# A change to a kernel

A Trainium2 kernel in raw Bass. Each change is traced through the code before it is run; then its result is given, and at the end why.

## The inputs

From the reference program:

~~~python
D_MODEL = 1024
BATCH = 1
SEQ = 512
DEPTH = 2
HEAD_DIM = 64
N_HEADS_SB = 4
N_HEADS_FOX = 4
DIL_PATTERNS = ((128, 1), (512, 4), (2048, 16))
N_HEADS_PER_DIL = 4
N_HEADS_DIL = N_HEADS_PER_DIL * len(DIL_PATTERNS)
N_HEADS_MEM = 4
N_MEM = 256
N_BRANCH = 4
Q_BLOCK = 128
ROPE_THETA = 10000.0
EPS = 1e-6
NEG_BIG = -1e4
W_SB = N_HEADS_SB * HEAD_DIM
W_FOX = N_HEADS_FOX * HEAD_DIM
W_DILQKV = N_HEADS_DIL * HEAD_DIM
W_DIL = N_HEADS_PER_DIL * HEAD_DIM
W_MEM = N_HEADS_MEM * HEAD_DIM
IN_SPLITS = (W_SB,) * 4 + (W_FOX,) * 4 + (N_HEADS_FOX,) + (W_DILQKV,) * 3 + (W_DIL, W_MEM, W_MEM, N_BRANCH * D_MODEL)
D_IN = 4 * W_SB + 4 * W_FOX + N_HEADS_FOX + 3 * W_DILQKV + W_DIL + 2 * W_MEM + N_BRANCH * D_MODEL
kernel_name = 'hybrid_sb_fox_dilated_mem_gated'
F32 = jnp.float32
_drawn_inputs = setup_inputs
def setup_inputs(seed: int = 0) -> dict:
    key = jax.random.key(seed)
    ks = jax.random.split(key, 13)
    def nrm(k, shape, fan_in):
        return jax.random.normal(k, shape, F32) * fan_in ** -0.5
    return {
        'x': jax.random.normal(ks[0], (BATCH, SEQ, D_MODEL), F32),
        'mem': jax.random.normal(ks[1], (BATCH, N_MEM, D_MODEL), F32),
        'ln_gain': 1.0 + 0.02 * jax.random.normal(ks[2], (DEPTH, D_MODEL), F32),
        'mem_ln_gain': 1.0 + 0.02 * jax.random.normal(ks[3], (DEPTH, D_MODEL), F32),
        'qk_gain': 1.0 + 0.02 * jax.random.normal(ks[4], (DEPTH, 6, HEAD_DIM), F32),
        'w_in': nrm(ks[5], (DEPTH, D_MODEL, D_IN), D_MODEL),
        'b_forget': jax.random.uniform(ks[6], (DEPTH, N_HEADS_FOX), F32, 2.0, 6.0),
        'w_mem_kv': nrm(ks[7], (DEPTH, D_MODEL, 2 * W_MEM), D_MODEL),
        'w_br_sb': nrm(ks[8], (DEPTH, W_SB, D_MODEL), W_SB),
        'w_br_fox': nrm(ks[9], (DEPTH, W_FOX, D_MODEL), W_FOX),
        'w_br_dil': nrm(ks[10], (DEPTH, W_DIL, D_MODEL), W_DIL),
        'w_br_mem': nrm(ks[11], (DEPTH, W_MEM, D_MODEL), W_MEM),
        'w_out': nrm(ks[12], (DEPTH, D_MODEL, D_MODEL), D_MODEL),
    }
def setup_inputs(seed=0):
    import zlib
    import numpy as np
    out = dict(_drawn_inputs(seed))
    spreads = {}
    factors = {'ln_gain': 5.208, 'mem_ln_gain': 8.0, 'qk_gain': 8.0}
    for name, (base, spread) in spreads.items():
        noise = np.random.default_rng([zlib.crc32(name.encode()), seed]).standard_normal(out[name].shape)
        drawn = base * np.exp(spread * noise) if base else spread * noise
        out[name] = __import__('jax').numpy.asarray(drawn.astype(out[name].dtype))
    for name, factor in factors.items():
        out[name] = (out[name] * factor).astype(out[name].dtype)
    return out
~~~

## The kernel

This version passes the check below. Parts that the changes do not touch are left out, as marked.

~~~python
from contextlib import ExitStack
import concourse.bass as bass
import numpy as np
from concourse import mybir
P = 128
D = 1024
S = 512
MEM = 256
DEPTH = 2
KT = D // P
HALF = KT // 2
TT = S // P
HD = 64
NH = 4
NG = 3
STRIDE = 4
ROPE_THETA = 10000.0
EPS = 1e-6
NEG = -1e30
EXP_CAP = 1e19
F_LOW = 32
BY_CLASS = 64
RAW_SLOTS = 4
SPLIT_SLOTS = 4
EARLY = SPLIT_SLOTS - 1
P_SLOTS = 3
ROOM_AT_END = 4
ROOM = 5
CONST_LOADS = 4 + 2 * DEPTH
F32 = mybir.dt.float32
F32R = mybir.dt.float32r
ALU = mybir.AluOpType
ACT = mybir.ActivationFunctionType
AX = mybir.AxisListType
DIL, SB, MM, FOX = "dil", "sb", "mem", "fox"
BRANCHES = (DIL, SB, MM, FOX)
W = NH * HD
COLS = {
# ... lines 39 to 44 left out
D_IN = GATE0 + 4 * D
GATE_ORDER = {SB: 0, FOX: 1, DIL: 2, MM: 3}
GAIN = {(FOX, "q"): 0, (FOX, "k"): 1, (DIL, "q"): 2, (DIL, "k"): 3, (MM, "q"): 4, (MM, "k"): 5}
OUT_BANK = (0, 1, 2, 0)
DIL_CHUNKS = 4
BLOCKS = {MM: (((0, 0, 2), (1, 2 * P, 2)), ((2, 0, 2), (3, 2 * P, 2))),
          FOX: (((3, 0, 4),), ((2, 0, 3), (0, 3 * P, 1)), ((1, 0, 2),))}
class Tile:
    def __init__(self, kind, branch, idx):
        self.kind, self.branch, self.idx = kind, branch, idx
        self.items = []
        self.n = 0
        self.width = MEM if kind in ("mk", "mv") else S
    @property
    def normed(self):
        return self.kind == "mk" or (self.kind in "qk" and self.branch != SB)
    @property
    def rope(self):
        return self.kind in "qk" and self.branch == DIL
    @property
    def raw(self):
        return self.kind not in ("g", "y", "o")
    @property
    def of_h(self):
        return self.kind not in ("mk", "mv", "y", "o")
def plan_layer():
    steps, tiles, stream = [], [], []
    def add(kind, *args):
        steps.append((kind, *args))
    def source(t):
        if t.kind in ("mk", "mv"):
            return [("kv", h, (t.idx + 2 * (t.kind == "mv")) * P) for h in range(2)]
        if t.kind == "g":
            return [("in", h, GATE0 + GATE_ORDER[t.branch] * D + t.idx * P) for h in range(2)]
        if t.kind == "y":
            return [(t.branch, 0, t.idx * P)]
        if t.kind == "o":
            return [("out", h, t.idx * P) for h in range(2)]
        return [("in", h, COLS[t.branch][t.kind] + t.idx * P) for h in range(2)]
    def source_tiles(item):
        return 2 if stream[item][0] in BRANCHES else HALF
    def new(kind, branch=None, idx=0):
        return new_together((kind, branch, idx))[0]
    def new_together(*names):
        group = [Tile(*name) for name in names]
        for t in group:
            t.n = len(tiles)
            tiles.append(t)
        for half in zip(*map(source, group)):
            for t, s in zip(group, half):
                t.items.append(len(stream))
                stream.append(s)
        return group
    def row_scores(p):
        return [[("row", DIL, 2 * p + e, c + i) for i in range(2) for e in range(2)] for c in range(0, DIL_CHUNKS, 2)]
    def room():
        return [("room",)]
    def stick_breaking():
        order = [(p, j) for p in range(2) for j in reversed(range(TT))]
        def both(kind, s):
            return [(kind, *order[s], e) for e in range(2)]
        split = []
# ... lines 107 to 125 left out
    def dilated():
        b = DIL
        order = [(p, c) for p in range(2) for c in range(DIL_CHUNKS)]
        later = []
        for s in range(len(order) + 1):
# ... lines 131 to 134 left out
            for e in range(2):
                for _ in range(min(2, len(later)) if e else 0):
                    yield [later.pop(0)]
                if s >= 1:
                    p, c = order[s - 1]
                    h = 2 * p + e
                    unit.append(("pv", b, h, c))
                yield unit
                unit = []
                if s == 0 and e == 0:
                    yield from [room()] * 2
                if s == 0 or c < DIL_CHUNKS - 1:
                    continue
                yield [("fin", b, h)]
                later += [("inv", b, h), ("room",), ("fin2", b, h)]
                if e:
                    later += [("pair", b, p), ("og", b, p)]
        yield from ([step] for step in later)
    def by_rows():
        order = [(b, p, i) for b in (MM, FOX) for p in range(2) for i in range(len(BLOCKS[b]))]
        def both(kind, s):
            return [(kind, *order[s], e) for e in range(2)]
        split = []
        for s in range(len(order) + 1):
            yield (both("rs", s) if s < len(order) else []) + (both("rt", s - 1) if s else [])
            if s < len(order):
                yield both("rd", s)
            if s == 1:
                yield from [room()] * 2
            if s:
                b, p, i = order[s - 1]
                last = i == len(BLOCKS[b]) - 1
                yield both("rv", s - 1) + split + ([("pair", b, p)] if last else [])
                split = [("og", b, p)] if last else []
        yield split
    waiting = {2: [], 3: [], 4: [], 5: []}
    def dense(group, others=(), lag=1, together=()):
        others = list(others)
        weight = sum(map(len, others))
        places = sum(source_tiles(n) for t in group for n in t.items)
        done = given = 0
        order = [(t, h, i) for h in range(2) for i in range(HALF) for t in together]
        order += [(t, h, i) for t in group if t not in together for h, item in enumerate(t.items) for i in range(source_tiles(item))]
        for t, h, i in order:
            item = t.items[h]
            if i == 0:
                add("split", item + SPLIT_SLOTS - 1)
            add("mm", t, h, i)
            done += 1
            while given * places < weight * done:
                unit = others.pop(0)
                steps.extend(unit)
                given += len(unit)
            if i < source_tiles(item) - 1:
                continue
            if h == 0:
                for r in waiting[2]:
                    if r.normed and ("low", r) not in steps[-200:]:
                        add("low", r)
                for r in waiting[5]:
                    add("post5", r)
                waiting[5] = []
                while waiting[2] and len(waiting[2]) >= max(lag, 1 + waiting[2][0].normed) and not (waiting[3] and waiting[3][-1].rope and waiting[2][0].rope):
                    waiting[3].append(waiting[2].pop(0))
                    add("post2", waiting[3][-1])
            if h == len(t.items) - 1:
                add("post1", t)
                for r in waiting[3]:
                    add("post3", r)
                for r in waiting[4]:
                    add("post4", r)
                waiting[5] = waiting[4]
                waiting[4] = [r for r in waiting[3] if r.rope]
                waiting[3] = []
                waiting[2].append(t)
    def pair_of(kind, b):
        return [new(kind, b, i) for i in range(2)]
    def named(*names):
        return [new(kind, MM if kind[0] == "m" else DIL, i) for kind, i in names]
    first = new_together(("q", DIL, 0), ("k", DIL, 0))
    dense(first + named(("q", 2), ("k", 2), ("q", 4), ("k", 4), ("q", 1), ("k", 1)),
          [room()] * 3 + [[("x_sum",)]] + [room()] * 2 + [[("mem_square",)]] + [room()] * 2 + [[("mem_rest",)]] + [room()] * 2 + [[("mem_sum",)]] + [room()], lag=2, together=first)
    dense(named(("v", 0), ("q", 3), ("k", 3), ("v", 2), ("q", 5), ("k", 5), ("v", 4)),
          [room()] * 2 + [unit for c in range(4) for unit in
                          ([("mem_high", c)] + ([("mem_low", c - 1)] if c else []), room())] + [[("mem_low", 3)], room()], lag=2)
    dense(named(("v", 1), ("mk", 0), ("v", 3), ("mk", 1), ("v", 5), ("z", 0), ("mv", 0), ("z", 1), ("mv", 1)),
          [room()] * 2 + row_scores(0) + [room()] * 6 + row_scores(1) + [room()] * 3 + [[("max", DIL)]] + [room()] * 4, lag=2)
    dense([new(kind, SB, i) for i in range(2) for kind in "qkv"] + [new("f", FOX)] + pair_of("z", SB)
# ... lines 223 to 236 left out
    def __init__(self, sem, keys):
        self.sem = sem
        self.n = {k: i + 1 for i, k in enumerate(keys)}
        assert len(self.n) == len(keys)
    def of(self, key, ago=0):
        return self.sem, self.n[key] + (Signal.now - ago) * len(self.n)
    def before(self, key):
        n = self.of(key)[1] - 1
        return (self.sem, n) if n else None
class Ring:
    def __init__(self, n, users):
        self.n, self.users = n, users
        self.at = {u[0]: i for i, u in enumerate(users)}
    def slot(self, user):
        return (self.at[user] + Signal.now * len(self.users)) % self.n
    def before(self, user):
        i = self.at[user] - self.n
        if i >= 0:
            return self.users[i][1].of(self.users[i][2])
        return self.users[i][1].of(self.users[i][2], ago=1) if Signal.now else None
# ... lines 257 to 268 left out
    square = np.stack([np.broadcast_to(a, (P, P)).astype(np.float32) for a in pack], 1)
# ... lines 270 to 274 left out
    return dict(square=square, pick=pick, rope=rope.astype(np.float32))
IDENT, ONES, HEADSUM, LATER, EARLIER, M_CAUSAL, M_STRICT, M_BAND, M_COMB_T, M_COMB = range(10)
def build(nc, x_in, mem_in_dram, ln_gain, mem_ln_gain, qk_gain, w_in, b_forget, w_mem_kv, w_br, w_out,
# ... lines 278 to 282 left out
    x_dram = nc.dram_tensor("x_scratch", (P, KT * S), F32, kind="Internal").ap()
    ctx = ExitStack()
    with ctx:
        def sb(name, shape, dt=F32):
            return ctx.enter_context(nc.sbuf_tensor(name, shape, dt))
        def bank(name):
            return ctx.enter_context(nc.psum_tensor(name, [P, 512], F32))
        def sem(name):
            return ctx.enter_context(nc.semaphore(name))
# ... lines 292 to 303 left out
        mem_rstd_row = sb("mem_rstd_row", [P, MEM])
        silu_z = sb("silu_z", [P, 2, 2, S])
        raw = sb("raw", [P, 2, S])
        sig = sb("sig", [P, 2, S])
        probs = sb("probs", [P, P_SLOTS, S])
        square = sb("square", [P, 2, S])
        normed = sb("normed", [P, S])
        turned = sb("turned", [P, S])
        x_rstd_row = sb("x_rstd_row", [P, S])
        inv_den = sb("inv_den", [P, S])
        o_norm = sb("o_norm", [P, S])
# ... lines 315 to 323 left out
        eps, one, qk_g = small[:, 0:1], small[:, 1:2], small[:, 2:2 + DEPTH * 6]
        ones = one.to_broadcast((P, P))
        xT = v_dil[:, 0:KT * S].rearrange("p (k s) -> p k s", k=KT)
# ... lines 327 to 337 left out
        og = {
            DIL: ([og_dil_hi[:, a, :] for a in range(2)], [og_dil_lo[:, a, :] for a in range(2)]),
            SB: ([dq_hi[:, 2 + a, :] for a in range(2)], [dq_lo[:, 2 + a, :] for a in range(2)]),
            MM: ([dq_hi[:, 4 + a, :] for a in range(2)], [dq_lo[:, 4 + a, :] for a in range(2)]),
            FOX: ([dk_hi[:, 2 + a, :] for a in range(2)], [dk_lo[:, 2 + a, :] for a in range(2)]),
        }
        m_hi = [dk_hi[:, i, :] for i in (0, 1, 4, 5)] + [t[:, i, :] for t in (dq_hi, sq_hi) for i in (0, 1)]
        m_lo = [dk_lo[:, i, :] for i in (0, 1, 4, 5)] + [t[:, i, :] for t in (dq_lo, sq_lo) for i in (0, 1)]
        sbz = [v_dil[:, i * S:(i + 1) * S] for i in range(4)]
        sbt = [v_dil[:, (4 + i) * S:(5 + i) * S] for i in range(2)]
        sbs = [v_dil[:, (6 + i) * S:(7 + i) * S] for i in range(2)]
        normed_of = [normed[:, :], o_norm[:, :]]
        turned_of = [turned[:, :], inv_den[:, :]]
        acc = [inv_den, o_norm]
        turned_probs = [inv_den[:, :], v_dil[:, KT * S:(KT + 1) * S]]
        row_den = forget_col
        gated = [probs[:, i, :] for i in range(2)]
        mem_part = lambda c, k: slice(c % 2 * S + k * MEM, c % 2 * S + (k + 1) * MEM)
        rc = lambda c: rconst[:, c if c == IDENT else c - 1, :]
        f = lambda ap: ap.bitcast(F32)
        ident = f(rc(IDENT))
# ... lines 359 to 361 left out
        T = bank("turn")
        R = [bank("score0"), bank("score1")]
# ... lines 364 to 367 left out
        setup_pool = sem("setup_pool")
        x_loaded = [sem(f"x_loaded{kt}") for kt in range(KT)]
        first_squares = sem("first_squares")
        first_h_hi = sem("first_h_hi")
        first_h_lo = sem("first_h_lo")
        first_summed = sem("first_summed")
        x_last = sem("x_last")
        out_stored = sem("out_stored")
        mem_in = sem("mem_in")
        x_saved = sem("x_saved")
        x_back = sem("x_back")
        w_in_sem = [sem(f"w_in{i}") for i in range(RAW_SLOTS)]
        w_hi_ready, w_lo_ready, w_used = sem("w_hi_ready"), sem("w_lo_ready"), sem("w_used")
        def signal(name, keys):
            return Signal(sem(name), list(keys))
        def posts(i, test):
            return [s[1].n for s in steps if s[0] == f"post{i}" and test(s[1])]
        def last_y(t):
            return (t.kind, t.branch, t.idx) == ("y", FOX, KT - 1)
        def plain(t):
            return t.branch == SB and t.kind in ("q", "k")
# ... lines 389 to 398 left out
        mem_rstd = signal("mem_rstd", ["ln", "exp"])
# ... lines 400 to 478 left out
        def bank_taken(t):
            if t.raw:
                return (f_raw, "sum") if t.kind == "f" else (raw_ready, t.n)
            return {"g": (g_kept, t.n), "y": (y_gated, t.n), "o": (x_new, t.idx)}[t.kind]
        def raw_through(t):
            if t.kind == "z":
                return z_ready, t.n
            if t.kind == "f":
                return f_sum, "softplus"
            if t.n in v_turned.n:
                return v_turned, t.n
            return (normed_ready, t.n) if t.normed else (qk_lo_ready, t.n)
# ... lines 491 to 512 left out
        def in_out_bank(s):
            return s[0] == "row" and s[3] % 2 == 1
        turn_users, score_users, probs_users, turned_probs_users = [], [], [], []
# ... lines 516 to 518 left out
        for s in steps:
# ... lines 520 to 523 left out
            elif s[0] == "post2" and s[1].n in v_turned.n:
                (out_users[2] if s[1].n in in_other_bank else turn_users).append((s[1].n, v_ready, s[1].n))
            elif s == ("max", DIL):
                turn_users.append((("max", DIL, 0), max_kept, DIL))
                out_users[2].append((("max", DIL, 1), max_ready, DIL))
            elif s[0] == "mem_sum":
                turn_users.append(("mem_sum", mem_rstd, "ln"))
            elif s[0] == "row":
                (out_users[s[2] % 2] if in_out_bank(s) else score_users).append((s, row_max, s[1:]))
            elif s[0] == "col":
                score_users.append((s, s_masked, s[1:]))
                probs_users.append((s[1:], pv_done, s[1:]))
            elif s[0] == "sb_z":
# ... lines 537 to 554 left out
        turn_ring, score_ring, probs_ring = Ring(1, turn_users), Ring(2, score_users), Ring(P_SLOTS, probs_users)
# ... lines 556 to 559 left out
        def wait(eng, what):
            if what:
                eng.wait_ge(*what)
        def rows_of(h):
            return slice(h % 2 * HD, h % 2 * HD + HD)
        def den_rows(h):
            return rows_of(h + 1)
        def flat(ap):
            return ap.rearrange("p a s -> p (a s)")
        def item_width(g):
            return (2 if stream[g % n_items][0] in BRANCHES else HALF) * P
        def global_item(n):
            return Signal.now * n_items + n
        def turn_place(t):
            return A1 if t.n in in_other_bank else T
        def score_bank(s):
            return (O, A0)[s[2] % 2] if in_out_bank(s) else R[score_ring.slot(s)]
        def score_free(s):
            return (out_ring[s[2] % 2] if in_out_bank(s) else score_ring).before(s)
        def turn_place_free(t):
            return (out_ring[2] if t.n in in_other_bank else turn_ring).before(t.n)
        def rope_place(t):
            return rope_tiles.index(t.n) % 2 if t.rope else 0
        def normed_place(t):
            return normed_of[rope_place(t)]
        def square_parts(t):
            i = square_ring.slot(t.n)
            if t.rope or t.kind == "mk":
                return [part[:, i, 0:t.width] for part in (og_dil_hi, og_dil_lo)]
            if t.kind == "q" and t.branch == FOX:
                return [part[:, t.idx, :] for part in (sq_hi, sq_lo)]
            return [part[:, 4 + i, :] for part in (dq_hi, dq_lo)]
        def cosine_place(t):
            return probs[:, 1 + rope_place(t), :]
        def turned_place(t):
            return turned_of[rope_place(t)]
        def halves_there(t):
            i = rope_tiles.index(t.n)
            return halves_in[i % 2], 64 * (Signal.now * len(rope_tiles) // 2 + i // 2 + 1)
        def x_square_place(kt):
            return sig[:, kt % 2, :] if kt else turned[:, :]
        def mem_square_place(c):
            return probs[:, 0, :] if c == 2 else sig[:, c % 2, :]
        def sb_width(j):
            return S - j * P
        def sig_place(t):
            return sig_dil[:, t.idx, :] if (t.kind, t.branch) == ("g", DIL) else sig[:, sig_ring.slot(t.n), :]
        def qk_place(t):
            if t.kind == "mk":
                return mk_hi[:, t.idx, :], mk_lo[:, t.idx, :]
            hi, lo = (q_of if t.kind == "q" else k_of)[t.branch]
            i = t.idx + (k_first[t.branch] if t.kind == "k" else 0)
            return hi[:, i, :], lo[:, i, :]
        def in_order(t, kept, src):
            if t.branch == DIL and t.idx >= 2:
                return kept.rearrange("p (r u) -> p r u", r=STRIDE), src.rearrange("p (u r) -> p r u", r=STRIDE)
            return kept, src
        @block.sync
        def _(sp):
            def load_item(g):
                layer, n = divmod(g, n_items)
                name, half, col = stream[n]
                if name in BRANCHES:
                    src = w_br[name][layer, :, :, col:col + P]
                    dst = w_raw[:, g % RAW_SLOTS, 0:2 * P].rearrange("p (k c) -> p k c", k=2)
                else:
                    full = {"in": w_in, "kv": w_mem_kv, "out": w_out}[name]
                    src = full[layer, :, half * HALF:(half + 1) * HALF, col:col + P]
                    dst = w_raw[:, g % RAW_SLOTS, :].rearrange("p (k c) -> p k c", k=HALF)
                sp.dma_start(dst, src).then_inc(w_in_sem[g % RAW_SLOTS], 16)
# ... lines 630 to 696 left out
        def _(pe):
            def mm(o, lhsT, rhs, start=False, stop=False):
                return nc.tensor.matmul(o, lhsT, rhs, start=start, stop=stop, skip_group_check=True)
            def three(o, wh, wl, xh, xl, start, stop):
                mm(o, wh, xh, start=start)
                mm(o, wh, xl)
                return mm(o, wl, xh, stop=stop)
            def three_twice(both, start):
                for part in range(3):
                    for o, wh, wl, xh, xl in both:
                        mm(o, wl if part == 2 else wh, xl if part == 1 else xh, start=start and part == 0)
            seen = {}
            def once(what):
                sem_, n = what
                if seen.get(sem_.num, 0) < n:
                    seen[sem_.num] = n
                    pe.wait_ge(sem_, n)
            for l in range(DEPTH):
                Signal.now = l
# ... lines 716 to 729 left out
                        once((first_h_lo, kt + 1))
                    return h_hi[:, kt, :], h_lo[:, kt, :]
                def qk_there(kind, branch, idx):
                    once(qk_lo_ready.of(tile_at[kind, branch, idx]))
                for s in steps:
                    kind = s[0]
                    if kind == "x_sum":
                        once((setup, 2))
                        wait(pe, turn_ring.before("x_sum"))
                        if l:
                            pe.wait_ge(*x_summed.of(KT - 1, ago=1))
                        else:
                            pe.wait_ge(first_summed, KT - 1)
                        mm(T[:, :], ones, turned[:, :], start=True, stop=True).then_inc(x_total.sem, 1)
                    elif kind == "mem_sum":
                        wait(pe, turn_ring.before("mem_sum"))
                        pe.wait_ge(*mem_added.of(3))
                        for i in range(2):
                            last = mm(T[:, 0:MEM], ones, sig[:, 0, i * MEM:(i + 1) * MEM], start=i == 0, stop=i == 1)
                        last.then_inc(mem_total.sem, 1)
                    elif kind == "mm":
                        t, half, i = s[1:]
                        g = global_item(t.items[half])
                        o = dense_bank[dense_ring.slot(t.n)][:, 0:t.width]
                        parts = item_width(g) // P
                        if half == 0 and i == 0:
                            wait(pe, dense_ring.before(t.n))
                        if i == 0:
                            pe.wait_ge(w_lo_ready, g + 1)
                        xh, xl = operand(t, half * HALF + i)
                        wh = w_hi[:, g % SPLIT_SLOTS, i * P:(i + 1) * P]
# ... lines 761 to 769 left out
                    elif kind == "post2" and s[1].normed:
                        t = s[1]
                        once((setup, 5))
                        wait(pe, turn_place_free(t))
                        o = turn_place(t)[:, 0:t.width]
                        pe.wait_ge(*square_lo_ready.of(t.n))
                        hi, lo = square_parts(t)
                        mm(o, rc(HEADSUM), hi, start=True)
                        last = mm(o, rc(HEADSUM), lo, stop=True)
                        last.then_inc(head_summed.sem, 1)
                    elif kind == "post2" and s[1].n in v_turned.n:
                        t = s[1]
                        once((setup, 5))
                        wait(pe, turn_place_free(t))
                        pe.wait_ge(*raw_ready.of(t.n))
                        src = raw[:, raw_ring.slot(t.n), :]
                        for i in range(t.width // P):
# ... lines 787 to 845 left out
                        def products(at, width, tile, keys, queries):
                            key_tile = tile + k_first[b]
                            three_twice([(o_[:, at:at + width], kh[r_, key_tile, keys], kl[r_, key_tile, keys],
                                          qh[r_, tile, queries], ql[r_, tile, queries]) for h_, r_, o_ in both], at == 0)
                        def less_maximum(h_, o, row, stop=False):
                            return mm(o, pick[:, h_:h_ + 1].to_broadcast((P, P)), row, stop=stop)
# ... lines 852 to 878 left out
                        def values(v, i, tile):
                            once(v_ready.of(tile))
                            return (v[:, i, pair, 0:2, :] if h % 2 == 0 else v[:, i, pair, 1:3, :])\
                                .rearrange("p s c -> p (s c)")
# ... lines 883 to 949 left out
                    elif kind == "sb_z":
# ... lines 951 to 962 left out
                        for o_ in banks:
                            mm(o_[:, 0:P], rc(IDENT), rc(M_STRICT), stop=True).then_inc(z_done.sem, 1)
                    elif kind == "sb_sum":
                        p, j, e = key = s[1:]
                        n = sb_n[key] % 4
                        if j == TT - 1:
                            wait(pe, out_ring[1 + e].before((SB, p)))
                        pe.wait_ge(*plus_lo.of(key))
                        a = (A0, A1)[e][:, j * P:S]
                        mm(a, rc(LATER), keep_hi[:, n, 0:sb_width(j)], start=j == TT - 1)
                        mm(a, rc(LATER), keep_lo[:, n, 0:sb_width(j)], stop=j == 0).then_inc(sum_done.sem, 1)
                    elif kind == "sb_pv":
                        p, j, e = key = s[1:]
                        pe.wait_ge(*a_ready.of(key))
                        if j:
                            n = sb_n[key] % 4
# ... lines 979 to 983 left out
                        if j == TT - 1:
                            wait(pe, out_ring[0].before((SB, p)))
                        once(v_ready.of(tile_at["v", SB, p]))
                        for e_ in range(2):
# ... lines 988 to 991 left out
        def _(act):
            def first_split(j):
                act.wait_ge(w_in_sem[j], 16)
                act.activation(w_hi[:, j, :], w_raw[:, j, :], ACT.Copy).then_inc(w_hi_ready, 1)
            def first_high(kt):
                act.wait_ge(x_loaded[kt], 16)
                act.activation(h_hi[:, kt, :], xT[:, kt, :], ACT.Copy, scale=ln_all[:, kt:kt + 1]).then_inc(first_h_hi, 1)
            def first_square(kt):
                if kt >= 3:
                    act.wait_ge(first_summed, kt - 2)
                act.activation(x_square_place(kt), xT[:, kt, :], ACT.Square).then_inc(first_squares, 1)
            act.preload_act_table_set("natural_log_exp_and_others")
            first_split(0)
            act.wait_ge(params_in, 16 * DEPTH)
            first_high(0)
            first_split(1)
            first_high(1)
            first_square(0)
            first_high(2)
            for kt in range(3, KT):
                first_square(kt - 2)
                first_high(kt)
                if kt in (3, 4):
                    first_split(kt - 1)
            first_square(KT - 2)
            first_square(KT - 1)
            act.wait_ge(setup, 2)
            for l in range(DEPTH):
                Signal.now = l
                def log_exp(t):
                    act.wait_ge(*sig_capped.of(t.n))
                    act.activation(sig_place(t), sig_place(t), ACT.Ln).then_inc(sig_ln.sem, 1)
                    act.wait_ge(*sig_ln.of(t.n))
                    act.activation(sig_place(t), sig_place(t), ACT.Exp, scale=-1.0).then_inc(sig_ready.sem, 1)
                for s in steps:
                    kind = s[0]
# ... lines 1028 to 1037 left out
                    elif kind == "post1" and s[1].kind == "o":
# ... lines 1039 to 1042 left out
                        act.activation(h_hi[:, kt, :], xT[:, kt, :], ACT.Copy,
                                       scale=ln_all[:, (l + 1) * KT + kt:(l + 1) * KT + kt + 1]).then_inc(h_hi_ready.sem, 1)
                        if kt >= 3:
                            act.wait_ge(*x_summed.of(kt - 2))
                        act.activation(x_square_place(kt), xT[:, kt, :], ACT.Square).then_inc(x_squares.sem, 1)
                    elif kind in ("mem_square", "mem_rest"):
                        act.wait_ge(mem_in, 64 * (l + 1))
                        for c in range(3) if kind == "mem_square" else (3,):
                            if c == 3:
                                act.wait_ge(*mem_added.of(1))
                            act.activation(mem_square_place(c), memT[:, c, :], ACT.Square).then_inc(mem_squared.sem, 1)
                    elif kind == "mem_sum":
                        act.wait_ge(*mem_total.of(0))
                        act.activation(mem_rstd_row[:, :], T[:, 0:MEM], ACT.Ln, scale=1.0 / D, bias=eps).then_inc(mem_rstd.sem, 1)
                        act.wait_ge(*mem_rstd.of("ln"))
                        act.activation(mem_rstd_row[:, :], mem_rstd_row[:, :], ACT.Exp, scale=-0.5).then_inc(mem_rstd.sem, 1)
                    elif kind == "x_sum":
                        act.wait_ge(*x_total.of(0))
                        act.activation(x_rstd_row[:, :], T[:, :], ACT.Ln, scale=1.0 / D, bias=eps)\
                            .then_inc(x_rstd.sem, 1)
                        act.wait_ge(*x_rstd.of("ln"))
                        act.activation(x_rstd_row[:, :], x_rstd_row[:, :], ACT.Exp, scale=-0.5).then_inc(x_rstd.sem, 1)
                    elif kind == "mem_high":
                        c = s[1]
# ... lines 1067 to 1070 left out
                    elif kind == "post1" and s[1].kind in ("z", "g"):
# ... lines 1072 to 1076 left out
                        else:
                            act.wait_ge(*g_kept.of(t.n))
                            src = sig_place(t)
                        act.activation(sig_place(t), src, ACT.Exp, scale=-1.0).then_inc(sig_exp.sem, 1)
                    elif kind == "post2" and s[1].kind in ("z", "g"):
                        log_exp(s[1])
                    elif kind == "post1" and s[1].normed:
# ... lines 1084 to 1086 left out
                        act.activation(square[:, square_ring.slot(t.n), 0:t.width], raw[:, raw_ring.slot(t.n), 0:t.width],
                                       ACT.Square).then_inc(squared.sem, 1)
                        act.wait_ge(*squared.of(t.n))
                        act.activation(square_parts(t)[0], square[:, square_ring.slot(t.n), 0:t.width], ACT.Copy)\
# ... lines 1091 to 1163 left out
                    elif kind == "og":
                        key = s[1:]
                        act.wait_ge(*pair_gated.of(key))
                        act.activation(og[key[0]][0][key[1]], o_norm[:, :], ACT.Copy).then_inc(og_hi_ready.sem, 1)
                    elif kind == "sb_soft":
                        key = s[1:]
# ... lines 1170 to 1174 left out
                        act.wait_ge(*z_exp.of(key))
                        act.activation(t_, t_, ACT.Ln, bias=one).then_inc(z_ln.sem, 1)
                    elif kind == "sb_plus":
                        key = s[1:]
# ... lines 1179 to 1193 left out
        def _(dve):
            dve.memset(eps, EPS).then_inc(setup, 1)
            dve.memset(one, 1.0).then_inc(setup, 1)
            def first_low(kt):
                dve.wait_ge(first_h_hi, kt + 1)
                dve.scalar_tensor_tensor(out=h_lo[:, kt, :], in0=xT[:, kt, :], scalar=ln_all[:, kt:kt + 1],
                                         in1=f(h_hi[:, kt, :]), op0=ALU.mult, op1=ALU.subtract).then_inc(first_h_lo, 1)
            def first_add(kt):
                dve.wait_ge(first_squares, kt + 1)
                if kt >= 2:
                    dve.wait_ge(first_summed, kt - 1)
                dve.tensor_tensor(turned[:, :], turned[:, :], x_square_place(kt), ALU.add).then_inc(first_summed, 1)
            dve.wait_ge(params_in, 16 * DEPTH)
            for kt in range(KT):
                first_low(kt)
                if kt >= 3:
                    first_add(kt - 2)
            first_add(KT - 2)
            first_add(KT - 1)
            def h_low(kt, layer):
                dve.wait_ge(*h_hi_ready.of(kt))
                dve.scalar_tensor_tensor(out=h_lo[:, kt, :], in0=xT[:, kt, :],
                                         scalar=ln_all[:, layer * KT + kt:layer * KT + kt + 1],
                                         in1=f(h_hi[:, kt, :]), op0=ALU.mult, op1=ALU.subtract).then_inc(h_lo_ready.sem, 1)
            def add_squares(kt):
                dve.wait_ge(*x_squares.of(kt))
                if kt >= 2:
                    dve.wait_ge(*x_summed.of(kt - 1))
                dve.tensor_tensor(turned[:, :], turned[:, :], x_square_place(kt), ALU.add).then_inc(x_summed.sem, 1)
            def constants_in_place():
                dve.wait_ge(const_in, 16 * CONST_LOADS)
                dve.wait_ge(setup_pool, 3)
                stage = flat(probs[:, :, :])
                for l in range(DEPTH):
                    last = dve.tensor_scalar(qk_g[:, 6 * l:6 * l + 6:2], qk_g[:, 6 * l:6 * l + 6:2], HD ** -0.5, None, ALU.mult)
                last.then_inc(setup, 1)
                dve.tensor_copy(rconst[:, :, :].rearrange("p a b -> p (a b)"), stage[:, 0:9 * P]).then_inc(setup, 1)
                dve.tensor_copy(pick[F_LOW:F_LOW + NH, 0:NH], stage[0:NH, 9 * P:9 * P + NH])
                dve.tensor_copy(pick[BY_CLASS:BY_CLASS + NH, NH:2 * NH], stage[0:NH, 9 * P:9 * P + NH])
                dve.tensor_copy(pick[0:NH, 0:NH], stage[0:NH, 9 * P:9 * P + NH]).then_inc(setup, 1)
                dve.wait_ge(setup, 5)
            constants_in_place()
            for l in range(DEPTH):
                Signal.now = l
                def cap(t):
                    dve.wait_ge(*sig_exp.of(t.n))
                    dve.tensor_scalar(sig_place(t), sig_place(t), EXP_CAP, 1.0, ALU.min, ALU.add)\
                        .then_inc(sig_capped.sem, 1)
                for s in steps:
# ... lines 1243 to 1391 left out
                        def masked(out_, a, mask):
                            part = by_tile[:, a:a + mask.shape[1], :]
                            return dve.tensor_tensor_reduce(out=part, in0=part, in1=mask, scale=-1.0, scalar=-NEG, op0=ALU.add,
                                                            op1=ALU.min, accum_out=out_)
# ... lines 1396 to 1426 left out
                        def masked(blocks, mask):
                            return dve.tensor_tensor(to[:, blocks, :], bank_[:, blocks, :], mask, ALU.add)
# ... lines 1429 to 1488 left out
                    elif kind == "sb_z":
# ... lines 1490 to 1497 left out
                        if n >= 2:
                            dve.wait_ge(*plus_ready.of(sbk[n - 2]))
                        dve.tensor_copy(sbz[n % 4][:, w], R[score_ring.slot(s)][:, w]).then_inc(z_kept.sem, 1)
                        dve.wait_ge(*z_kept.of(key))
                        z = sbz[n % 4][:, w]
# ... lines 1503 to 1522 left out
        def _(pool):
            for padded in (pick[:, :], forget_r[:, :], negmax_r[:, :]):
                pool.memset(f(padded), 0.0).then_inc(setup_pool, 1)
            f_items = tiles[tile_at["f", FOX, 0]].items
            def low(g):
                pool.wait_ge(w_hi_ready, g + 1)
                if g % n_items in f_items:
                    by_tile = lambda ap: ap.rearrange("p (k c) -> p k c", c=P)
                    high, whole = by_tile(w_hi[:, g % SPLIT_SLOTS, :]), by_tile(w_raw[:, g % RAW_SLOTS, :])
                    pool.tensor_tensor(high[:, :, F_LOW:F_LOW + NH], whole[:, :, 0:NH], f(high[:, :, 0:NH]), ALU.subtract)\
                        .then_inc(w_lo_ready, 1)
                    return
                c = slice(0, item_width(g))
                pool.tensor_tensor(w_lo[:, g % SPLIT_SLOTS, c], w_raw[:, g % RAW_SLOTS, c],
                                   f(w_hi[:, g % SPLIT_SLOTS, c]), ALU.subtract).then_inc(w_lo_ready, 1)
            for g in range(EARLY):
                low(g)
            for l in range(DEPTH):
                Signal.now = l
                for s in steps:
                    kind = s[0]
                    if kind == "split":
                        g = global_item(s[1])
                        if g >= all_items:
                            continue
                        if g >= SPLIT_SLOTS:
                            pool.wait_ge(w_used, g - SPLIT_SLOTS + 1)
                        low(g)
                    elif kind == "post1" and (s[1].kind, s[1].branch, s[1].idx) == ("v", DIL, 0):
                        if l:
                            pool.wait_ge(x_saved, 16 * KT * l)
                            pool.wait_ge(*h_lo_ready.of(KT - 1, ago=1))
                            pool.wait_ge(*x_squares.of(KT - 1, ago=1))
                        pool.memset(v_dil[:, :].rearrange("p (a s c) -> p a s c", s=3, c=HD)[:, :, 1, :], 1.0)\
                            .then_inc(ones_set.sem, 1)
                    elif kind in ("mem_square", "mem_rest"):
                        for c in (1, 2) if kind == "mem_square" else (3,):
                            pool.wait_ge(*mem_squared.of(c))
                            if c >= 2:
                                pool.wait_ge(*mem_added.of(c - 1))
                            pool.tensor_tensor(sig[:, 0, :], sig[:, 0, :], mem_square_place(c), ALU.add).then_inc(mem_added.sem, 1)
                    elif kind == "post3" and s[1].kind == "z":
                        t = s[1]
                        pool.wait_ge(*mem_lo_ready.of(3))
                        b = BRANCHES.index(t.branch)
                        if b >= 2:
                            pool.wait_ge(*pair_gated.of((BRANCHES[b - 2], t.idx)))
                        elif l:
                            pool.wait_ge(*pair_gated.of((BRANCHES[b + 2], t.idx), ago=1))
                        pool.wait_ge(*sig_ready.of(t.n))
                        pool.tensor_tensor(silu_z[:, b % 2, t.idx, :], raw[:, raw_ring.slot(t.n), :], sig_place(t), ALU.mult)\
                            .then_inc(z_ready.sem, 1)
                    elif kind == "post3" and s[1].rope:
                        t = s[1]
                        pool.wait_ge(*normed_ready.of(t.n))
                        pool.tensor_tensor(cosine_place(t), normed_place(t), rope[:, 0, :], ALU.mult).then_inc(cos_done.sem, 1)
                    elif kind == "post1" and s[1].kind == "y" and s[1].branch != DIL and not last_y(s[1]) \
                            and (s[1].branch, s[1].idx) != (MM, KT - 1):
# ... lines 1581 to 1604 left out
def kernel(x, mem, ln_gain, mem_ln_gain, qk_gain, w_in, b_forget, w_mem_kv,
# ... lines 1606 to 1608 left out
    def features_down(g):
        return np.asarray(g).reshape(DEPTH, KT, P).transpose(0, 2, 1)
    def features_apart(t):
        return t.reshape(-1, KT, P).transpose(2, 1, 0)
# ... lines 1613 to 1624 left out
    ap = {k[3:]: nc.dram_tensor(k, v.shape, mybir.dt.from_np(v.dtype), kind="ExternalInput").ap()
          for k, v in arrays.items()}
    result = nc.dram_tensor("result", (P, KT, S), F32, kind="ExternalOutput").ap()
    def rows_split(w):
        return w.rearrange("l (k p) c -> l p k c", p=P)
# ... lines 1630 to 1637 left out
~~~

## The check

Each version is built for the chip and then run in the instruction-level simulator with its race detector on. The run must end, and the outputs must be finite and agree with the reference within bounds. A version can fail by a data race, a semaphore race, a deadlock, NaN or inf, wrong values, a read of memory that it has not written, or a refusal by the build. The simulator fills memory that was never written with NaN and refuses most reads of bytes that still belong to an earlier tile. The race detector takes semaphore waits and drains, with what follows from them, as order. Queue order serves between TensorE's matmuls and transposes, except in the row-tile case below; on another engine it does not order a compute instruction's write after an earlier compute instruction's read, whatever the distance. It also counts as data races, when nothing orders them, two engines on one PSUM bank and 32-partition quadrant, reads included; two matmuls from different row tiles of one tiling mode into one bank and quadrant; and two Pool instructions in which different Q7 cores both read or both write the same 16 partitions, the cores being counted from each operand's start partition. A wait on an engine's compute instruction covers its earlier compute instructions. Most reads of SBUF or PSUM bytes last written under another tensor's name are refused, padding included.

## Change 1, to the kernel above

~~~diff
--- before.py
+++ after.py
@@ -141,8 +141,6 @@
                     unit.append(("pv", b, h, c))
                 yield unit
                 unit = []
-                if s == 0 and e == 0:
-                    yield from [room()] * 2
                 if s == 0 or c < DIL_CHUNKS - 1:
                     continue
                 yield [("fin", b, h)]
@@ -155,17 +153,18 @@
         def both(kind, s):
             return [(kind, *order[s], e) for e in range(2)]
         split = []
-        for s in range(len(order) + 1):
-            yield (both("rs", s) if s < len(order) else []) + (both("rt", s - 1) if s else [])
-            if s < len(order):
-                yield both("rd", s)
-            if s == 1:
-                yield from [room()] * 2
-            if s:
-                b, p, i = order[s - 1]
+        for s in range(len(order) + 2):
+            unit = []
+            if s >= 2:
+                b, p, i = order[s - 2]
                 last = i == len(BLOCKS[b]) - 1
-                yield both("rv", s - 1) + split + ([("pair", b, p)] if last else [])
-                split = [("og", b, p)] if last else []
+                unit += both("rv", s - 2) + ([("pair", b, p)] if last else [])
+            unit += both("rs", s) if s < len(order) else []
+            unit += both("rt", s - 1) if 1 <= s <= len(order) else []
+            yield unit + (both("rd", s) if s < len(order) else [])
+            yield split + room()
+            yield from [room()] * 2
+            split = [("og", b, p)] if s >= 2 and last else []
         yield split
     waiting = {2: [], 3: [], 4: [], 5: []}
     def dense(group, others=(), lag=1, together=()):
@@ -213,7 +212,7 @@
         return [new(kind, MM if kind[0] == "m" else DIL, i) for kind, i in names]
     first = new_together(("q", DIL, 0), ("k", DIL, 0))
     dense(first + named(("q", 2), ("k", 2), ("q", 4), ("k", 4), ("q", 1), ("k", 1)),
-          [room()] * 3 + [[("x_sum",)]] + [room()] * 2 + [[("mem_square",)]] + [room()] * 2 + [[("mem_rest",)]] + [room()] * 2 + [[("mem_sum",)]] + [room()], lag=2, together=first)
+          [[("x_sum",)]] + [room()] * 2 + [[("x_sum_first",)]] + [room()] + [[("mem_square",)]] + [room()] * 2 + [[("mem_rest",)]] + [room()] + [[("mem_sum",)]] + [room()], lag=2, together=first)
     dense(named(("v", 0), ("q", 3), ("k", 3), ("v", 2), ("q", 5), ("k", 5), ("v", 4)),
           [room()] * 2 + [unit for c in range(4) for unit in
                           ([("mem_high", c)] + ([("mem_low", c - 1)] if c else []), room())] + [[("mem_low", 3)], room()], lag=2)
@@ -349,6 +348,8 @@
         normed_of = [normed[:, :], o_norm[:, :]]
         turned_of = [turned[:, :], inv_den[:, :]]
         acc = [inv_den, o_norm]
+        first_square_place = [turned[:, :], sig[:, 0, :], sig[:, 1, :], normed[:, :], o_norm[:, :], inv_den[:, :],
+                              square[:, 0, :], square[:, 1, :]]
         turned_probs = [inv_den[:, :], v_dil[:, KT * S:(KT + 1) * S]]
         row_den = forget_col
         gated = [probs[:, i, :] for i in range(2)]
@@ -527,7 +528,7 @@
                 turn_users.append((("max", DIL, 0), max_kept, DIL))
                 out_users[2].append((("max", DIL, 1), max_ready, DIL))
             elif s[0] == "mem_sum":
-                turn_users.append(("mem_sum", mem_rstd, "ln"))
+                score_users.append((s, mem_rstd, "ln"))
             elif s[0] == "row":
                 (out_users[s[2] % 2] if in_out_bank(s) else score_users).append((s, row_max, s[1:]))
             elif s[0] == "col":
@@ -733,7 +734,9 @@
                     once(qk_lo_ready.of(tile_at[kind, branch, idx]))
                 for s in steps:
                     kind = s[0]
-                    if kind == "x_sum":
+                    if kind in ("x_sum", "x_sum_first"):
+                        if (kind == "x_sum") != bool(l):
+                            continue
                         once((setup, 2))
                         wait(pe, turn_ring.before("x_sum"))
                         if l:
@@ -742,10 +745,10 @@
                             pe.wait_ge(first_summed, KT - 1)
                         mm(T[:, :], ones, turned[:, :], start=True, stop=True).then_inc(x_total.sem, 1)
                     elif kind == "mem_sum":
-                        wait(pe, turn_ring.before("mem_sum"))
+                        wait(pe, score_ring.before(s))
                         pe.wait_ge(*mem_added.of(3))
                         for i in range(2):
-                            last = mm(T[:, 0:MEM], ones, sig[:, 0, i * MEM:(i + 1) * MEM], start=i == 0, stop=i == 1)
+                            last = mm(R[score_ring.slot(s)][:, 0:MEM], ones, sig[:, 0, i * MEM:(i + 1) * MEM], start=i == 0, stop=i == 1)
                         last.then_inc(mem_total.sem, 1)
                     elif kind == "mm":
                         t, half, i = s[1:]
@@ -997,9 +1000,7 @@
                 act.wait_ge(x_loaded[kt], 16)
                 act.activation(h_hi[:, kt, :], xT[:, kt, :], ACT.Copy, scale=ln_all[:, kt:kt + 1]).then_inc(first_h_hi, 1)
             def first_square(kt):
-                if kt >= 3:
-                    act.wait_ge(first_summed, kt - 2)
-                act.activation(x_square_place(kt), xT[:, kt, :], ACT.Square).then_inc(first_squares, 1)
+                act.activation(first_square_place[kt], xT[:, kt, :], ACT.Square).then_inc(first_squares, 1)
             act.preload_act_table_set("natural_log_exp_and_others")
             first_split(0)
             act.wait_ge(params_in, 16 * DEPTH)
@@ -1053,10 +1054,12 @@
                             act.activation(mem_square_place(c), memT[:, c, :], ACT.Square).then_inc(mem_squared.sem, 1)
                     elif kind == "mem_sum":
                         act.wait_ge(*mem_total.of(0))
-                        act.activation(mem_rstd_row[:, :], T[:, 0:MEM], ACT.Ln, scale=1.0 / D, bias=eps).then_inc(mem_rstd.sem, 1)
+                        act.activation(mem_rstd_row[:, :], R[score_ring.slot(s)][:, 0:MEM], ACT.Ln, scale=1.0 / D, bias=eps).then_inc(mem_rstd.sem, 1)
                         act.wait_ge(*mem_rstd.of("ln"))
                         act.activation(mem_rstd_row[:, :], mem_rstd_row[:, :], ACT.Exp, scale=-0.5).then_inc(mem_rstd.sem, 1)
-                    elif kind == "x_sum":
+                    elif kind in ("x_sum", "x_sum_first"):
+                        if (kind == "x_sum") != bool(l):
+                            continue
                         act.wait_ge(*x_total.of(0))
                         act.activation(x_rstd_row[:, :], T[:, :], ACT.Ln, scale=1.0 / D, bias=eps)\
                             .then_inc(x_rstd.sem, 1)
@@ -1202,7 +1205,7 @@
                 dve.wait_ge(first_squares, kt + 1)
                 if kt >= 2:
                     dve.wait_ge(first_summed, kt - 1)
-                dve.tensor_tensor(turned[:, :], turned[:, :], x_square_place(kt), ALU.add).then_inc(first_summed, 1)
+                dve.tensor_tensor(turned[:, :], turned[:, :], first_square_place[kt], ALU.add).then_inc(first_summed, 1)
             dve.wait_ge(params_in, 16 * DEPTH)
             for kt in range(KT):
                 first_low(kt)
~~~

### Trace

1. The hunks in order.
- `dilated`: two `room` units after the first unit are removed.
- `by_rows`: the loop gets `len(order) + 2` trips. `rv(s-2)` comes before `rs(s)`, `rt(s-1)` and `rd(s)`; rooms are added and `og` moves.
- First `dense` call: `x_sum` goes to the front and a new step `x_sum_first` is added. The rooms change.
- `first_square_place`: eight places over `turned`, `sig`, `normed`, `o_norm`, `inv_den` and `square`.
- Ring users: `mem_sum` moves from bank T to the score ring.
- TensorE: `x_sum` runs only in layer 1 and `x_sum_first` only in layer 0. `mem_sum` writes a score bank.
- ScalarE: `first_square` loses its wait. The `mem_sum` and `x_sum` branches follow the same moves.
- VectorE: `first_add` reads the new places.

2. `first_square_place`. Are eight buffers distinct? The list holds turned, sig 0, sig 1, normed, o_norm, inv_den, square 0 and square 1, each [P, S]. `first_square(kt)` runs once for every kt from 0 to 7, so no place is written twice. The removed wait was `first_summed, kt - 2`, which protected the reuse of two sig slots; there is no reuse now. `first_add(1)` waits `first_squares` 2, reads turned and sig 0, and increments `first_summed` to 1. `first_add(7)` waits `first_squares` 8 and `first_summed` 6, and increments to 7. KT - 1 = 7 is what TensorE waits for. Each wait closes its sum.

3. Later writers of those places. ScalarE writes `square[:, square_ring.slot(t.n)]` in `post1`. Is that ordered behind `first_add(6)` and `first_add(7)`? The visible TensorE wait on `first_summed` 7 leads through `x_total` to ScalarE's `x_sum_first`. A raw tile kept by VectorE after its adds would give the same order. The place of `x_sum_first` in ScalarE's stream therefore matters, and it is computed next.

4. Positions in the first `dense` call. The group has 8 tiles with 2 halves of 4, so `places` = 64. The new `others` count 1 (x_sum) + 2 rooms + 1 (x_sum_first) + 1 + 1 (mem_square) + 2 + 1 (mem_rest) + 1 + 1 (mem_sum) + 1 = 12. A unit is emitted while `given * places < weight * done`.
- `x_sum`: 0 < 12, after matmul place 1.
- `x_sum_first`, given = 3: 192 < 12 * done. At done = 16 this is 192 < 192, false; at done = 17 it is 192 < 204, true. It follows place 17.
- The old list weighed 3+1+2+1+2+1+2+1+1 = 14, with `x_sum` also at given = 3: 192 < 14 * 14 = 196, so it followed place 14.

5. What lies between places 14 and 17? `together=first` interleaves q0 and k0: places 1 to 8 are half 0 and 9 to 16 are half 1, with q0 on odd and k0 on even places. The last half of q0 ends at place 15, where `add("post1", t)` is made; k0 follows at 16. Place 17 is `("mm", q2, 0, 0)`. The old sequence was x_sum, post1 q0, post1 k0, mm q2. The new one is post1 q0, post1 k0, mm q2, x_sum_first.

6. Who needs the row statistic? `x_rstd_row` is written only by ScalarE in this step, from T after `x_total`. `h_hi` is `xT` times `ln_all` alone, so the projection in the dense bank still lacks 1/rms of x. A raw tile is taken out of the bank by VectorE under `raw_ready`; its branch is left out, so a wait on `x_rstd` "exp" there is not seen. The place where such a factor belongs is that evacuation, since `raw` feeds `square` and the head norm directly. A head norm would nearly cancel the factor, so a plain copy for normed tiles cannot be excluded by the printed lines.

7. ScalarE's stream with that wait. At `post1` of q0 it squares `raw[:, raw_ring.slot(t.n), ...]`, so it must first wait for `raw_ready` of q0. VectorE gives that after `x_rstd` "exp". ScalarE produces "exp" in `x_sum_first`, which now follows `post1` q0 in its own loop over `steps`. ScalarE is strict FIFO, so the later activation cannot overtake. The cycle is ScalarE post1 q0 → VectorE raw q0 → ScalarE x_sum_first.

8. TensorE's stream. `mm` at half 0, i 0 does `wait(pe, dense_ring.before(t.n))`. The printed banks are T, two R, O, A0 and A1: six of the eight 2 KiB banks. That leaves two for dense output, with the lines that name them left out. q0 and k0 hold both, so q2 at place 17 waits for `bank_taken(q0)` = `(raw_ready, q0)`. The matmul giving `x_total` comes after it. If VectorE needs `x_rstd`, TensorE is in the same cycle without ScalarE's help. In the old order `x_total` was issued at place 14, ahead of both.

9. Can a left-out pass over `steps` move the step? Lines 223 to 236 are not shown. Nothing printed moves anything but the order of emission.

10. Layer 1. `x_sum` follows place 1 and waits for `x_summed.of(KT - 1, ago=1)`, which is complete after the previous layer's `o` tiles. `turn_ring.before("x_sum")` gives the last T user of the layer before. `x_sum_first` is skipped by `(kind == "x_sum") != bool(l)`. Each layer makes one `x_total` increment, so the counts stay right.

11. First use of T in layer 0. `post2` of q0 is added when q2's half 0 ends, at place 20, with `waiting[2]` of length 2. `x_sum_first` at 17 is still ahead, so T's ring order holds.

12. `mem_sum` in the score ring. It follows place 54 (640 < 648). Its key is the step `s`, used alike by `before(s)` and `slot(s)`. The next score user waits for `mem_rstd` "ln", the activation that reads the bank. TensorE and ScalarE both name `R[score_ring.slot(s)]`, so they agree in layer 1 too, whatever its parity.

13. `by_rows`, with `order` of 2*2 + 2*3 = 10. At s = 0: rs 0, rd 0. At s = 1: rs 1, rt 0, rd 1. At s = 2: rv 0, rs 2, rt 1, rd 2. At s = 10: rv 8, rt 9. At s = 11: rv 9 and its pair; `last` is set, and the closing `yield split` sends the final `og`. `rt(s-1)` comes after `rv(s-2)`, so the two turned places never need four holders. Every step appears once. The bodies of rs, rt and rv are left out, so their finer waits stay open.

14. Weighing. Storage for the squares, `mem_sum` and the step counts close on printed lines. The likeliest fault is that `x_sum_first` slips from place 14 to 17, behind post1 q0 and the first matmul of q2. With the row factor applied when raw is taken, both ScalarE and TensorE wait in a ring at the start of layer 0, on every schedule. The forecast is a hang; the reservation is the unseen VectorE branch.

Verdict before the run: it deadlocks (chance of passing: 27 in 100).

### Result

The version deadlocked.

~~~text
DeadlockException: Deadlock detected!
simulate(): machine quiescent with 11 timeline(s) still parked — deadlock:
  Core 0: DVE waits for ACT, ACT waits for DVE.
  Core 0: DVE is stuck at I-11362 (TensorTensor, kernel.py:1282): x_rstd (Sem174) is 0 and must be >= 2. ACT I-8413 (Activation, kernel.py:1064) would add 1, but comes 6 instructions after I-8402, where ACT is stuck; 3 more instructions would add to it.
  Core 0: ACT is stuck at I-8402 (Activation, kernel.py:1090): raw_ready (Sem137) is 0 and must be >= 1. DVE I-11362 (TensorTensor, kernel.py:1282) would add 1, but DVE is stuck at it; 89 more instructions would add to it.
  Core 0: SP is stuck at I-93 (DMACopy, kernel.py:630): w_lo_ready (Sem126) is 7 and must be >= 8. PL I-14019 (TensorTensor, kernel.py:1539) would add 1, but PL is stuck at it; 396 more instructions would add to it.
  Core 0: PL is stuck at I-14019 (TensorTensor, kernel.py:1539): w_hi_ready (Sem125) is 7 and must be >= 8. ACT I-8411 (Activation, kernel.py:1037) would add 1, but co
~~~

## Trying a fix

Steps 4 to 8 found this fault: DVE at I-11362 needs x_rstd 2, ACT at I-8402 needs raw_ready 1, and ACT's I-8413 comes after I-8402. The repair must put `x_sum_first` before `post1` of q0; moving one room behind it leaves later places unchanged.

~~~diff
--- before.py
+++ after.py
@@ -213,5 +213,5 @@
     first = new_together(("q", DIL, 0), ("k", DIL, 0))
     dense(first + named(("q", 2), ("k", 2), ("q", 4), ("k", 4), ("q", 1), ("k", 1)),
-          [[("x_sum",)]] + [room()] * 2 + [[("x_sum_first",)]] + [room()] + [[("mem_square",)]] + [room()] * 2 + [[("mem_rest",)]] + [room()] + [[("mem_sum",)]] + [room()], lag=2, together=first)
+          [[("x_sum",)]] + [room()] + [[("x_sum_first",)]] + [room()] * 2 + [[("mem_square",)]] + [room()] * 2 + [[("mem_rest",)]] + [room()] + [[("mem_sum",)]] + [room()], lag=2, together=first)
     dense(named(("v", 0), ("q", 3), ("k", 3), ("v", 2), ("q", 5), ("k", 5), ("v", 4)),
           [room()] * 2 + [unit for c in range(4) for unit in
~~~

With two steps given, 128 < 12 * done first holds at done = 11, so `x_sum_first` precedes `post1` of q0 at place 15 and the q2 matmul at 17. Its `first_summed` 7 comes from streams that finish before their step loops. The total stays 12, so `mem_square` and `mem_sum` keep their places. The hang at the start hid the reordered `by_rows` and the new score ring parity, whose left-out bodies are the main risk. Chance of passing: 69 in 100.

The patched version passed the check.

The run confirms that the deadlock is gone and that the reordered `by_rows` and the moved `mem_sum` pass with it; it was not run on a chip, and no hunk was tested alone. The patch cures the fault and keeps every hunk of the change. TensorE now waits for `first_summed` after place 11, against 14 originally. Two more `room` units at the end of the failing list would, by the same count, give weight 14 and place 14, also ahead of `post1` of q0; that list was not run.

## Why change 1 failed

On an in-order engine, a step that produces a value must precede the first step whose wait depends on it. `dense` places each step by the share of the total weight already given, so the whole list decides the order. The original list had weight 14 and put `x_sum` after place 14, one place ahead of `post1` of the first q tile; nothing else protected it.

A chip would hang too: the Trainium skill's PSUM page calls ScalarE and VectorE queues strict FIFO, and the semaphore waits are in the code.

The trace in hindsight. The forecast was right, by the true cause. Steps 4, 5 and 7 decided it. Step 8 is false in "the same cycle without ScalarE's help": `x_rstd` is incremented only by ScalarE, so TensorE's ring also runs through it: VectorE waits for ScalarE's `x_rstd`, ScalarE for `x_total`, TensorE for `raw_ready`. The printed part of the message does not name TensorE, and the two dense banks were inferred from left-out lines. Steps 6 and 7 rested on the unseen VectorE branch; the message settles that it waits for `x_rstd` >= 2. It also settles step 9's doubt, since no left-out pass moved the step clear of the cycle. The recounts in steps 4, 11, 12 and 13 hold, and the patched version passed with the moves of steps 12 and 13 in it. Step 12 is false in "the next score user", though nothing turned on it: the score ring is `Ring(2, score_users)`, so the user that waits for `mem_rstd` "ln" is the second one after `mem_sum`, the next in the same bank.

To carry over. When a list of interleaved steps is lengthened or shortened, recompute the place of each producer step from the weight formula, and check that it still precedes, on its in-order engine, the first step that waits for something depending on it.
